# A change to a kernel

A Trainium2 kernel in raw Bass. Each change is traced through the code before it is run; then its result is given, and at the end why.

## The inputs

From the reference program:

~~~python
D_MODEL = 1024
BATCH = 1
SEQ = 512
DEPTH = 2
DEC_BATCH = 8
DEC_SEQ = 4
PAST_LEN = 4096
PAGE_SIZE = 128
HEAD_DIM = 64
GROUP_W = D_MODEL // 4
N_GH = GROUP_W // HEAD_DIM
D_MIX = 4 * GROUP_W
N_MEM = 256
XA_HEADS = 4
XA_HEAD_DIM = D_MODEL // XA_HEADS
D_FF = 4 * D_MODEL
CONV_W = 4
RGLRU_C = 8.0
RW_DECAY_RANK = D_MODEL // 16
RW_A_RANK = D_MODEL // 16
RW_GATE_RANK = D_MODEL // 8
RWKV_W = 3 * GROUP_W + RW_DECAY_RANK + RW_A_RANK + RW_GATE_RANK
MLSTM_W = 4 * GROUP_W + 2 * N_GH
RET_W = 4 * GROUP_W
RGLRU_W = 2 * GROUP_W
N_IN = MLSTM_W + RET_W + RGLRU_W + RWKV_W
CHUNK = 64
ROPE_BASE = 10000.0
ALPHA = (2.0 * DEPTH) ** 0.25
BETA = (8.0 * DEPTH) ** -0.25
LN_EPS = 1e-5
HEAD_EPS = 1e-6
RWKV_GN_EPS = 64e-5
kernel_name = 'hymba_mlstm_retnet_rglru_rwkv7_decoder_step'
F32 = jnp.float32
~~~

The reference program's inputs, by name, type and shape:

~~~text
x_prompt: float32 [1, 512, 1024]
x_sample: float32 [8, 4, 1024]
state_mlstm_C: float32 [2, 8, 4, 64, 64]
state_mlstm_n: float32 [2, 8, 4, 64]
state_mlstm_m: float32 [2, 8, 4]
state_ret: float32 [2, 8, 4, 64, 64]
state_rglru_h: float32 [2, 8, 256]
state_rglru_conv: float32 [2, 8, 3, 256]
state_rwkv_S: float32 [2, 8, 4, 64, 64]
state_rwkv_shift: float32 [2, 8, 1024]
cache_mem_k: float32 [2, 8, 256, 4, 256]
cache_mem_v: float32 [2, 8, 256, 4, 256]
mem_prompt: float32 [1, 256, 1024]
ln_in_g: float32 [1024]
ln_in_b: float32 [1024]
w_in: float32 [2, 1024, 3592]
mlstm_b_i: float32 [2, 4]
mlstm_b_f: float32 [2, 4]
mlstm_g: float32 [2, 256]
ret_g: float32 [2, 256]
conv_w: float32 [2, 4, 256]
conv_b: float32 [2, 256]
rg_w_a: float32 [2, 4, 64, 64]
rg_b_a: float32 [2, 256]
rg_w_x: float32 [2, 4, 64, 64]
rg_b_x: float32 [2, 256]
rg_lam: float32 [2, 256]
rwkv_mu: float32 [2, 1024]
rwkv_w0: float32 [2, 256]
rwkv_w2: float32 [2, 64, 256]
rwkv_a0: float32 [2, 256]
rwkv_a2: float32 [2, 64, 256]
rwkv_g2: float32 [2, 128, 256]
rwkv_k_k: float32 [2, 256]
rwkv_k_a: float32 [2, 256]
rwkv_r_k: float32 [2, 4, 64]
rwkv_lnx_g: float32 [2, 256]
rwkv_lnx_b: float32 [2, 256]
w_out: float32 [2, 1024, 1024]
ln1_g: float32 [2, 1024]
ln1_b: float32 [2, 1024]
xa_wq: float32 [2, 1024, 1024]
xa_wk: float32 [2, 1024, 1024]
xa_wv: float32 [2, 1024, 1024]
xa_wo: float32 [2, 1024, 1024]
ln2_g: float32 [2, 1024]
ln2_b: float32 [2, 1024]
w_up: float32 [2, 1024, 4096]
w_down: float32 [2, 4096, 1024]
ln3_g: float32 [2, 1024]
ln3_b: float32 [2, 1024]
~~~

## The kernel

This version passes the check below. Parts that the changes do not touch are left out, as marked.

~~~python
from contextlib import ExitStack
import concourse.bass as bass
from concourse import mybir
F32 = mybir.dt.float32
ALU = mybir.AluOpType
ACT = mybir.ActivationFunctionType
AX = mybir.AxisListType
P = 128
D = 1024
KC = D // P
DEPTH = 2
SEQ = 512
# ... lines 13 to 15 left out
NT = SEQ + NS
# ... lines 17 to 29 left out
QSCALE = HD ** -0.5
# ... lines 31 to 34 left out
EXT = 2048 + 2 * 544 + 2 * 512 + 180
# ... lines 36 to 46 left out
SLABS_IN = [(2056, 16), (2568, 20), (3080, 24), (0, 0), (512, 4), (1032, 8), (1544, 12)]
# ... lines 48 to 64 left out
    inv = (10000.0 ** (-np.arange(32, dtype=np.float32) / 32)).astype(np.float32)
# ... lines 66 to 100 left out
    sp = np.zeros((P, 2, P))
    sg = np.zeros((P, H, P))
    for h in range(H):
        for pr in range(2):
# ... lines 105 to 126 left out
    table, at, n = [], {}, 0
    for k, a in c.items():
        a = np.asarray(a, np.float32).reshape(P, -1)
        at[k] = (n, a.shape[1])
# ... lines 131 to 144 left out
    def at(self, name, n):
        self[name]
        return self.base.get(name, 0) + n
# ... lines 148 to 151 left out
    def up(self, ins, name, by=1):
        ins.then_inc(self[name], by)
        self.count[name] += by
        return self.count[name]
class Banks:
    def __init__(self, sig, psum):
        self.sig, self.psum = sig, psum
        self.uses = [0] * 8
        self.turn = {}
# ... lines 161 to 163 left out
        self.turn = {(("last",) + k if k[0] == "dt" else k): t for k, t in self.turn.items() if k[0] in ("dt", "xT")}
    def begin(self, pe, key, b):
        assert key not in self.turn, key
        if self.uses[b]:
# ... lines 168 to 173 stand in the diff
    def take(self, eng, key):
        b, n = self.turn[key]
        eng.wait_ge(self.sig[f"full{b}"], n)
        return self.psum[:, b, :]
    def give(self, ins, key):
        ins.then_inc(self.sig[f"free{self.turn[key][0]}"], 1)
    def given(self, eng, key):
        b, n = self.turn[key]
        eng.wait_ge(self.sig[f"free{b}"], n)
def build(nc, A, O, table, where):
    with ExitStack() as ctx:
        def sb(name, cols):
            return ctx.enter_context(nc.sbuf_tensor(name, [P, cols], F32))
        con = sb("con", table.shape[1])
        big = sb("big", 32 * NT)
        xT = sb("xT", KC * NT)
        xtok = sb("xtok", 5 * D)
        ring = sb("ring", 2 * KC * W512)
        tmp = sb("tmp", TMP)
        ext = sb("ext", EXT)
        sm = sb("sm", 88)
        psum = ctx.enter_context(nc.psum_tensor("psum", [P, 8, 512], F32))
        def const(name, *shape):
            a, n = where[name]
            v = con[:, a:a + n]
            if len(shape) == 2:
                v = v.rearrange("p (a b) -> p a b", a=shape[0])
            return v
        def cols(t, at, *shape):
            n = 1
            for s in shape:
                n *= s
            v = t[:, at:at + n]
            if len(shape) == 2:
                v = v.rearrange("p (a b) -> p a b", a=shape[0])
            if len(shape) == 3:
                v = v.rearrange("p (a b c) -> p a b c", a=shape[0], b=shape[1])
            if len(shape) == 4:
                v = v.rearrange("p (a b c d) -> p a b c d", a=shape[0], b=shape[1], c=shape[2])
            return v
        def z(f, n=1):
            v = big[:, f * NT:(f + n) * NT]
            return v if n == 1 else v.rearrange("p (n t) -> p n t", n=n)
        def bc(ap, shape):
            return ap.broadcast_to(shape)
        xTv = cols(xT, 0, KC, NT)
        xk = cols(xtok, 0, 5, D)
        wring = cols(ring, 0, 2, KC, W512)
# ... lines 222 to 225 left out
        ident = const("ident")
# ... lines 227 to 233 left out
        def ln_vector(v, sig, ln, T, at):
# ... lines 235 to 246 left out
            v.wait_ge(sig["v"], sig.up(v.scalar_tensor_tensor(x, x, mv[:n, T, 0:1], lnp[:n, 0, :], ALU.subtract, ALU.mult), "v"))
            v.wait_ge(sig["ln_rstd"], 5 * ln + at + 1)
            sig.up(v.scalar_tensor_tensor(x, x, rstd[:n, T:T + 1], lnp[:n, 1, :], ALU.mult, ALU.add), "ln_done")
        def ln_scalar(s, sig, ln, T, at):
# ... lines 251 to 253 left out
            s.wait_ge(sig["s"], sig.up(s.activation(r, mv[:n, T, 1:2], ACT.Ln, bias=const("eps")[:n, 3:4]), "s"))
# ... lines 255 to 290 left out
        sig = Signals(nc, ctx, "")
        bk = Banks(sig, psum)
        for l in range(DEPTH):
# ... lines 294 to 296 left out
            LN0_ORDER = (0, 1, 2, 3, 4) if l == 0 else (0, 1, 2, 4, 3)
            N_ROW_DMAS = len(ROWS) + 2
# ... lines 299 to 306 stand in the diff
                    sp.wait_ge(sig["wright"], sig.at("wright", 3))
                    bk.take(sp, (("wout", "part", 0), ("wout", 1, 3))[n - 11])
                elif n < 15:
# ... lines 310 to 349 left out
            placed = {"tmp": 0}
# ... lines 351 to 357 left out
            oc1 = cols(tmp, region("tmp", 126), 126)
# ... lines 359 to 364 stand in the diff
            wg2 = cols(tmp, region("tmp", 256), 2, P)
# ... lines 366 to 377 left out
            X5 = cols(tmp, region("tmp", 2 * NT), 2, NT)
# ... lines 379 to 389 left out
            dpad = cols(xtok, 0, 2, 2, 2, P)
# ... lines 391 to 425 left out
            HT = NT // 2
            KH = KC // 2
            T_HALVES = (slice(0, HT), slice(HT, NT))
            zx = cols(big, 0, 4, KH, HT)
            zw = cols(big, 8 * NT, 2, 4, KH, P)
            def up_blocks(u):
                c = (u % 2) * W256
                return slice(c, c + P), slice(c + P, c + 2 * P)
            def quadrants(v, pre, u, ha, hb):
                tt = v.tensor_tensor
                t1, t2 = T_HALVES
                def product(i):
                    return bk.take(v, (pre, u, i))[:, :HT]
# ... lines 439 to 456 left out
            def z_pair(pe, u):
                w = slab_pe(pe, 1 + u // 2)
                a, b = up_blocks(u)
                s_ = zw[:, u % 2]
                t1, t2 = T_HALVES
# ... lines 462 to 475 left out
            def zx_sum(v, i):
                t1, t2 = T_HALVES
                x11, x12 = xTv[:, :KH, t1], xTv[:, :KH, t2]
                x21, x22 = xTv[:, KH:, t1], xTv[:, KH:, t2]
                if i in (1, 3):
                    v.wait_ge(sig["zx"], sig.at("zx", i))
                left, right = ((x12, x11), (x22, zx[:, 0]), (x22, x12), (x21, zx[:, 1]))[i]
                sig.up(v.tensor_tensor(zx[:, i], left, right, ALU.subtract), "zx")
            def zw_sums(v, u):
                slab_wait(v, 1 + u // 2)
                w, s_ = wring[:, (1 + u // 2) % 2], zw[:, u % 2]
                a, b = up_blocks(u)
                sig.up(v.tensor_tensor(s_[:, 0], w[:, :KH, b], w[:, KH:, b], ALU.add), "zw")
                v.wait_ge(sig["zw"], sig.at("zw", 4 * u + 1))
                sig.up(v.tensor_tensor(s_[:, 1], s_[:, 0], w[:, :KH, a], ALU.subtract), "zw")
# ... lines 491 to 496 stand in the diff
            def segs(v):
# ... lines 498 to 512 left out
            def z_wait(eng, *fs):
                f = max(fs, key=ZPOS.get)
                bk.given(eng, ("z", f, 0))
                bk.given(eng, ("z", f, 1))
            def slab_wait(eng, n):
                if n < 2:
                    eng.wait_ge(sig[f"first{n}"], 16 * (l + 1))
                elif n == 17:
                    eng.wait_ge(sig["slab_up"], sig.at("slab_up", 16))
                else:
                    eng.wait_ge(sig[f"slab{n % 2}"], sig.at(f"slab{n % 2}", 16 * (n // 2 - (n > 17 and n % 2))))
            def slab_pe(pe, n):
                slab_wait(pe, n)
                return up_first if n == 17 else wring[:, n % 2, :, :]
            def after(eng, ins, name):
                eng.wait_ge(sig[name], sig.up(ins, name))
            def product(pe, key, bank, rhs, lhsT_list, parts=(0, 1)):
                n = len(lhsT_list)
                m = lhsT_list[0].shape[1]
                for part in parts:
                    c = HALVES[part][1]
                    b, w = bank + 2 * part, c.stop - c.start
                    ps = bk.begin(pe, key + (part,), b)
                    for k in range(n):
                        ins = pe.matmul(ps[:m, :w], lhsT_list[k], rhs(k)[:, c], start=(k == 0), stop=(k == n - 1))
                    bk.filled(ins, key + (part,))
            def x_product(pe, key, bank, lhsT_list, parts=(0, 1)):
                product(pe, key, bank, lambda k: xTv[:, k, :], lhsT_list, parts)
            def drain(eng, key, fn):
                for part, c in HALVES:
                    ps = bk.take(eng, key + (part,))
# ... lines 544 to 557 stand in the diff
            FILL_AB_S = 4
# ... lines 559 to 586 stand in the diff
                if l == 0:
                    pe.wait_ge(sig["ident"], 16)
# ... lines 589 to 601 left out
            def head_scalar(s, z_half):
                f0 = SLABS_IN[0][1]
                if l == 0:
                    s.preload_act_table_set(LN_EXP)
                    s.wait_ge(sig["ident"], 16)
# ... lines 607 to 629 left out
            def first_loads(sp):
# ... lines 631 to 633 left out
                sp.dma_start(con[:, :n_first], table[:, :n_first]).then_inc(sig.dma("ident"), 16)
# ... lines 635 to 643 left out
            Y = [z(f) for f in (6, 7, 14, 15, 18, 19, 20, 21)]
# ... lines 645 to 657 left out
            def wout_product(pe, p, i, bank):
                ta, tb = (slice(TILES[T][0], TILES[T][0] + P) for T in TOKEN_PAIRS[p])
                w0, w1 = wring[:, 1], wring[:, 0]
                sums = wout_left[p]
                left = {1: lambda k: Y[k][:, ta], 2: lambda k: Y[4 + k][:, ta], 4: lambda k: Y[4 + k][:, tb],
                        5: lambda k: sums[0][:, k, :], 6: lambda k: sums[1][:, k, :], 3: lambda k: sums[2][:, k, :],
                        7: lambda k: sums[3][:, k, :]}[i]
                right = {1: w0[:, 0:4], 2: w0[:, 4:8], 3: w1[:, 4:8], 4: wout_right[2], 5: wout_right[0], 6: wout_right[1], 7: w1[:, 0:4]}[i]
                pair_product(pe, "wout", p, i, bank, left, right)
            def wout_ahead(pe):
                slab_wait(pe, 11)
# ... lines 669 to 676 left out
            def wout_early(pe):
                for n in "AB":
                    pe.wait_ge(sig["y" + n], sig.at("y" + n, 1))
                slab_wait(pe, 12)
# ... lines 681 to 697 left out
            def wout_sums(v):
# ... lines 699 to 701 left out
                slab_wait(v, 11)
                slab_wait(v, 12)
# ... lines 704 to 745 left out
            with nc.Block() as block:
                @block.tensor
                def _(pe):
# ... lines 749 to 776 left out
                    pe.wait_ge(sig["small_w"], sig.at("small_w", 16 * N_SMALL_W))
# ... lines 778 to 806 left out
                    for i in range(2):
                        product(pe, ("g2", i), i % 2, lambda k: z(27)[:, :], [wg2[:, i, :]])
                    gemm(3, (3,))
# ... lines 810 to 823 stand in the diff
                        for i, pair in enumerate(((X2, X4), (z(ZK_D, 2), z(ZV_D, 2)))):
                            ps = bk.begin(pe, ("dtok", T, i), (5, 7)[i]).rearrange("p (a c) -> p a c", a=4)
                            for j in range(2):
# ... lines 827 to 838 stand in the diff
                                    tc = slice(t0 + c.start, t0 + c.stop)
                                    w = c.stop - c.start
                                    ins = pe.matmul(ps[c, pr, :, :, :w], left[:, pr, tc], dpad[:, pr, :, :, c], start=True, stop=True)
                            bk.filled(ins, ("dsc", T, i))
                        levels = (1, 2, 4, 8, 16, 32) if T < 4 else (1, 2)
                        for li, m in enumerate(levels):
                            last = m == levels[-1]
                            spare_products(pe, ("om", T, m), FILL_OM, (0, 1))
                            pe.wait_ge(sig["om"], sig.at("om", OM0[T] + li + 1))
                            ps = bk.begin(pe, ("X", T, m), 2)[:, 0:256].rearrange("p (h t) -> p h t", h=H)
                            om = OmT[:, (OM0[T] + li) % 2]
# ... lines 850 to 884 left out
                        if T < 4:
# ... lines 886 to 902 left out
                            for cc in range(2):
                                c0 = cc * 64
                                cn = 2 * T + cc
# ... lines 906 to 928 left out
                                for i in range(2):
                                    for pr in range(2):
                                        for a in range(2):
                                            r = slice(a * HD, a * HD + HD)
                                            right = SAn[c, 2 * a + pr, :] if i == 0 else Dtok[c, 3, pr, r]
# ... lines 934 to 938 left out
                                pe.wait_ge(sig["ostate"], sig.at("ostate", cn + 1))
                                for i in range(2):
                                    for pr in range(2):
                                        for a in range(2):
                                            h, r = 2 * pr + a, slice(a * HD, a * HD + HD)
                                            left = Dtok[c, 3, pr, r] if i == 0 else SAn[c, 2 * a + pr, :]
                                            ins = pe.matmul(o[r, pr, :], left, (KM, BM)[i][c, h, 1, :], start=False, stop=(i == 1),
# ... lines 946 to 951 stand in the diff
                                    for a in range(2):
# ... lines 953 to 1018 left out
                    def head_mean(pre, ht, i):
                        product(pe, (pre + "mu", i), 4 + i, lambda k: ht[:, i, :], [const("mean64")])
# ... lines 1021 to 1037 stand in the diff
                        ps = bk.begin(pe, (pre + "tr", T), bank).rearrange("p (a c) -> p a c", a=4)
                        for j, f in enumerate((zk, zk + 1, zv, zv + 1)):
                            ins = pe.transpose(ps[:n, j, :], z(f)[:, t0:t0 + n], ident)
# ... lines 1041 to 1063 left out
                    def outputs(pre, T, bank):
# ... lines 1065 to 1073 left out
                        if T == 4:
                            for pr in range(2):
                                for b in range(NB):
                                    for a in range(2):
                                        r = slice(a * HD, a * HD + HD)
                                        ins = pe.matmul(nd[r, 0, pr, TS * b:TS * b + TS], (Cs if pre == "A" else Rs)[r, pr, b, :],
                                                        q_[r, pr, a, TS * b:TS * b + TS], start=(pr == 0 and b == 0), stop=False,
                                                        skip_group_check=True)
# ... lines 1082 to 1094 left out
                        for w in widths:
                            for pr in range(2):
                                for a in range(2):
                                    left = (v_[:n, 2 * pr + a, 0:HD], const("ones")[:n, :])[w]
# ... lines 1099 to 1106 left out
                        else:
# ... lines 1108 to 1121 left out
                            for w in widths:
                                for pr in range(2):
                                    for a in range(2):
                                        r = slice(a * HD, a * HD + HD)
                                        state = (Cb[r, pr, 0:HD], nb_[r, pr, :])[w] if pre == "A" else Rb[r, pr, :]
                                        right = X2[r, pr, t0:t0 + n] if pre == "A" else qx[r, pr, :]
# ... lines 1128 to 1147 left out
                    for T in range(4):
                        outputs("B", T, 2)
                        front(T + 1)
                        spare_products(pe, ("ab", T, 1), FILL_AB[1][T][0], (3, 3))
                        key_scores("B", T + 1, 6)
                        outputs("A", T, 0)
# ... lines 1154 to 1160 stand in the diff
                    sample_state("A", 0)
                    bk.given(pe, ("Bnd", 4))
# ... lines 1163 to 1177 left out
                def _(v):
# ... lines 1179 to 1206 left out
                    def graw_rows(ps, c):
                        ts(graw[0:4, c], ps[0:4], bif[0:4, 0:1], None, ALU.add)
                        return ts(graw[32:36, c], ps[32:36], bif[32:36, 1:2], None, ALU.add)
                    def token_shift(g):
                        f0 = 20 + 4 * g
                        z_wait(v, f0 + 3)
# ... lines 1213 to 1215 left out
                        v.wait_ge(sig["oc1"], sig.up(ins, "oc1"))
# ... lines 1217 to 1221 left out
                    z_wait(v, 19)
# ... lines 1223 to 1258 left out
                    v.wait_ge(sig["zs"], sig.at("zs", 1))
# ... lines 1260 to 1277 left out
                    token_shift(1)
                    v.wait_ge(sig["zs"], sig.at("zs", 2))
# ... lines 1280 to 1285 stand in the diff
                        v.wait_ge(sig["con"], 16)
                    for i in range(2):
                        ins = v.tensor_tensor_scan(X1[:, i, :], const("keep_d"), T28[:, i, :], 0.0, ALU.mult, ALU.add)
# ... lines 1289 to 1292 left out
                    for i in range(2):
                        ins = ts(X5[:, i, :], T30[:, i, :], prm("rwkv_k_a", i), omka[:, i:i + 1], ALU.mult, ALU.add)
                    one(ins)
                    one(tt(z(ZK_D, 2), z(ZK_D, 2), X5, ALU.mult))
# ... lines 1297 to 1302 stand in the diff
                    one(tt(X2, X4, X2, ALU.mult))
                    one(tt(X4, X4, T30, ALU.mult))
                    v.wait_ge(sig["expd"], sig.at("expd", 3))
                    tt(X4, X4, X1, ALU.mult)
                    v.tensor_copy(epc[:, :, 0:8], T28[:, :, 63:SEQ:64])
                    v.tensor_copy(epc[:, :, 8:16], segs(T28)[:, :, :, 3])
# ... lines 1309 to 1320 stand in the diff
                        tt(other, other, const("sin"), ALU.mult)
                        one(tt(z(f), z(f), const("cos"), ALU.mult))
# ... lines 1323 to 1352 left out
                    def center(pre, ht):
                        for i in range(2):
                            drain(v, (pre + "mu", i), lambda ps, c: tt(ht[:, i, c], ht[:, i, c], ps, ALU.subtract))
                        sig.up(v.memset(sm[:, 82:83], 0.0), pre + "cen")
# ... lines 1357 to 1362 stand in the diff
                            bk.give(tt(dst[:n, :, :, :w], ps[:n, :, :, :w],
                                       mask[:n].unsqueeze(1).broadcast_to([n, H, 2, w]), ALU.mult), ("dsc", T, i))
                            bk.given(v, ("dsc", T, i))
                        levels = (1, 2, 4, 8, 16, 32) if T < 4 else (1, 2)
                        idb = const("ident64")[:n, :w].unsqueeze(1).broadcast_to([n, H, w])
                        for li, m in enumerate(levels):
                            if m == 1:
                                v.wait_ge(sig["om"], sig.at("om", OM0[T] + 1))
                                tt(DmT[:n, :, :w], idb, OmT[:n, OM0[T] % 2, :, :w], ALU.subtract)
                                ps = bk.take(v, ("X", T, 1))[:, 0:256].rearrange("p (h t) -> p h t", h=H)
                                bk.give(tt(Dm[:n, :, :w], idb, ps[:n, :, :w], ALU.subtract), ("X", T, 1))
                                bk.given(v, ("X", T, 1))
                                continue
                            if m != levels[-1]:
                                ps = bk.take(v, ("D", T, m))[:, 0:256].rearrange("p (h t) -> p h t", h=H)
# ... lines 1378 to 1386 stand in the diff
                                c0, cn = 64 * cc, 2 * T + cc
                                bk.take(v, ("SA", cn))
                                bk.take(v, ("SAb", cn))
                                bk.give(stt(SAn[c0:c0 + 64].rearrange("p (a q) v -> p a (q v)", a=2), psum[c0:c0 + 64, 2:4, 0:128], -1.0,
                                            UV[c0:c0 + 64].rearrange("p (a q) v -> p a (q v)", a=2), ALU.mult, ALU.subtract), ("SA", cn))
                                ps = bk.take(v, ("st", cn))[:, 0:128].rearrange("p (q v) -> p q v", q=2)
                                v.wait_ge(sig["STe"], sig.at("STe", cn + 1))
# ... lines 1394 to 1399 stand in the diff
                            rope(0)
# ... lines 1401 to 1563 left out
                    center("B", z(ZQ_B, 2))
                    decode_states("B")
# ... lines 1566 to 1571 stand in the diff
                    ps = bk.take(v, ("orow2",))
                    bk.give(v.tensor_copy(orow2[:36, :], ps[:36, :P]), ("orow2",))
                    wout_sums(v)
                @block.scalar
                def _(s):
# ... lines 1577 to 1588 left out
                    def z_half(f, half, c):
                        fn = ACT.Sigmoid if f in (6, 7) else ACT.Silu if f in (14, 15) else ACT.Copy
                        scale = QSCALE if f in (2, 3, 10, 11) else 1.0
                        ps = bk.take(s, ("z", f, half))
                        bk.give(act(z(f)[:, c], ps[:, 0:c.stop - c.start], fn, scale=scale), ("z", f, half))
                    def kv_half(n, nt):
# ... lines 1595 to 1600 left out
                        name, c = (("p_mem_k", "p_mem_v")[(n - 7) // 2]), (n - 7) % 2 * W512
                        out = O[name][bass.ds(l, 1)].rearrange("a b (t p) h d -> p (a b t) (h d)", p=P)
# ... lines 1603 to 1613 stand in the diff
                        drain(s, key, lambda ps, c: act(dst[:, c], ps, fn, **kw_))
                    head_scalar(s, z_half)
# ... lines 1616 to 1620 left out
                    z_wait(s, 19)
# ... lines 1622 to 1641 left out
                    s.wait_ge(sig["t1"], sig.at("t1", 1))
# ... lines 1643 to 1650 left out
                    s.wait_ge(sig["zs"], sig.at("zs", 2))
# ... lines 1652 to 1669 left out
                    spare_tiles("bonus")
                    for T in range(5):
                        t0, n = TILES[T]
                        for i in range(2):
# ... lines 1674 to 1679 stand in the diff
                            ps = bk.take(s, ("X", T, m))[:, 0:256].rearrange("p (h t) -> p h t", h=H)
                            w = min(n, CH)
                            bk.give(act(Xm[:n, :, :w], ps[:n, :, :w], ACT.Copy), ("X", T, m))
                        spare_tiles(("inv", T))
                        if T < 4:
# ... lines 1685 to 1690 left out
                            for cc in range(2):
                                cn = 2 * T + cc
# ... lines 1693 to 1701 left out
                            spare_tiles(("inv", T))
# ... lines 1703 to 1733 left out
                    spare_tiles(("D", 1))
# ... lines 1735 to 1743 left out
                            spare_tiles(("bc", q, pr))
# ... lines 1745 to 1760 left out
                    spare_tiles("kv")
# ... lines 1762 to 1765 left out
                def _(g):
# ... lines 1767 to 1774 left out
                    for gr in range(2):
                        if gr == 0:
                            z_wait(g, 23)
                            g.wait_ge(sig["rows"], sig.at("rows", 16 * N_ROW_DMAS))
                            bk.given(g, ("prow",))
                        else:
                            z_wait(g, 27)
# ... lines 1782 to 1801 left out
                            done(g.tensor_copy(dpad[r, :, a, 1, :n], z(ZR_D, 2)[r, :, t0:t0 + n]), "dpad")
# ... lines 1803 to 1838 left out
                def _(sp):
                    def lay(name):
                        return A[name][bass.ds(l, 1)]
                    def slab(n, src):
                        slab_read(sp, n - 2)
                        sp.dma_start(wring[:, n % 2], src).then_inc(sig.dma(f"slab{n % 2}"), 16)
# ... lines 1845 to 1873 left out
                    sp.dma_start(wgate[:, :, 0:8], gsrc).then_inc(sig.dma("small_w"), 16)
                    for i, name in enumerate(("rg_w_a", "rg_w_x")):
                        for a in range(2):
                            r = slice(a * HD, a * HD + HD)
                            src = A[name][bass.ds(l, 1)].rearrange("z (q a) i j -> a i (z q) j", a=2)[a]
                            sp.dma_start(wax[r, i, :, r], src).then_inc(sig.dma("small_w"), 16)
                    for i, name in enumerate(("rwkv_w2", "rwkv_a2")):
                        sp.dma_start(wwa[i * 64:i * 64 + 64, 2 * i:2 * i + 2, :].rearrange("p f c -> p (f c)"),
                                     A[name][bass.ds(l, 1)].rearrange("a k n -> (a k) n")).then_inc(sig.dma("small_w"), 16)
                    sp.dma_start(wg2.rearrange("p f c -> p (f c)"), A["rwkv_g2"][bass.ds(l, 1)].rearrange("a k n -> (a k) n")).then_inc(sig.dma("small_w"), 16)
                    sp.dma_start(bif[0:4, 0:1], A["mlstm_b_i"][bass.ds(l, 1)].rearrange("a h -> h a"), allow_slow_non_contiguous=True).then_inc(sig.dma("small_w"), 16)
                    sp.dma_start(bif[32:36, 1:2], A["mlstm_b_f"][bass.ds(l, 1)].rearrange("a h -> h a"), allow_slow_non_contiguous=True).then_inc(sig.dma("small_w"), 16)
# ... lines 1886 to 1894 left out
                    put("p_shift", orow1[0:8, :], lambda o: o.rearrange("a b (f p) -> (a b f) p", p=P), lambda: None)
                    put("s_shift", orow1[8:72, :], lambda o: o.rearrange("a b (f p) -> (a b f) p", p=P), lambda: None)
# ... lines 1897 to 1903 stand in the diff
                            src, dst = 32 * (q ^ 1), 32 * q
                            sp.dma_start(z((16, 28)[i], 2)[dst:dst + 32], z((ZQ_B, ZK_B)[i], 2)[src:src + 32]).then_inc(sig.dma("other"), 16)
# ... lines 1906 to 1918 left out
                    for name, dst, sem in (("state_mlstm_C", Cs, "As"), ("state_ret", Rs, "Bs")):
                        for pr in range(2):
                            src = A[name][bass.ds(l, 1), :, 2 * pr:2 * pr + 2].rearrange("a b h k v -> (h k) (a b) v")
                            sp.dma_start(dst[:, pr], src).then_inc(sig.dma(sem), 16)
# ... lines 1923 to 1955 left out
            sums = cols(tmp, 10244, 4)
            inv = cols(tmp, 10248, 4)
# ... lines 1958 to 1983 left out
            SQ = 3
# ... lines 1985 to 1989 left out
            def mlp_tensor(pe):
                def turn_down(q, pair):
                    if q < SQ:
                        bk.given(pe, ("dn", q, 0))
                        bk.given(pe, ("dn", q, 6))
                        bank = (7 * (18 + q)) % 8 if q < SQ - 1 else (1, 2, 3)[pair]
                    else:
                        bank = (4, 5, 6)[pair]
# ... lines 1998 to 2057 left out
                def first_products(q, g):
                    if g % 2 == 0:
                        slab_wait(pe, 25 + 2 * q + g // 2)
# ... lines 2061 to 2099 left out
                slab_wait(pe, 25 + 2 * SQ)
# ... lines 2101 to 2103 left out
                slab_wait(pe, 26 + 2 * SQ)
# ... lines 2105 to 2122 left out
            def mlp_vector(v):
# ... lines 2124 to 2132 left out
                def w_sum(u, i):
                    w, s_ = up_first if u < 2 else wring[:, (17 + u // 2) % 2], wsum[:, u % 2]
                    a, b = up_blocks(u)
                    if i == 0:
                        slab_wait(v, 17 + u // 2)
# ... lines 2138 to 2154 left out
                def block_sums(q, g):
# ... lines 2156 to 2165 left out
                    if g % 2 == 0:
                        slab_wait(v, 25 + 2 * q + g // 2)
# ... lines 2168 to 2266 left out
            with nc.Block() as block:
                @block.tensor
                def _(pe):
# ... lines 2270 to 2411 left out
                    slab_wait(pe, 15)
                    slab_wait(pe, 16)
# ... lines 2414 to 2458 left out
                def _(v):
# ... lines 2460 to 2492 left out
                    def qw_sums(u):
                        slab_wait(v, 13 + u // 2)
# ... lines 2495 to 2529 left out
                    def right_sums(which):
                        slab_wait(v, 15)
                        slab_wait(v, 16)
# ... lines 2533 to 2549 left out
                        sig.up(v.tensor_tensor(Pm, Pm, inv.unsqueeze(2).broadcast_to([P, H, NMEM]), ALU.mult), "P")
# ... lines 2551 to 2565 left out
                    sig.up(v.tensor_scalar(Ps, Ps, inv[:, 0:1], None, ALU.mult), "P")
# ... lines 2567 to 2744 left out
    arrays, ins, outs = {}, {}, {}
# ... lines 2746 to 2748 left out
        ins[name] = nc.dram_tensor("in_" + name, a.shape, F32, kind="ExternalInput").ap()
# ... lines 2750 to 2757 left out
~~~

## The check

Each version is built for the chip and then run in the instruction-level simulator with its race detector on. The run must end, and the outputs must be finite and agree with the reference within bounds. A version can fail by a data race, a semaphore race, a deadlock, NaN or inf, wrong values, a read of memory that it has not written, or a refusal by the build. The simulator fills memory that was never written with NaN and refuses most reads of bytes that still belong to an earlier tile. The race detector takes semaphore waits and drains, with what follows from them, as order. Queue order serves between TensorE's matmuls and transposes, except in the row-tile case below; on another engine it does not order a compute instruction's write after an earlier compute instruction's read, whatever the distance. It also counts as data races, when nothing orders them, two engines on one PSUM bank and 32-partition quadrant, reads included; two matmuls from different row tiles of one tiling mode into one bank and quadrant; and two Pool instructions in which different Q7 cores both read or both write the same 16 partitions, the cores being counted from each operand's start partition. A wait on an engine's compute instruction covers its earlier compute instructions. Most reads of SBUF or PSUM bytes last written under another tensor's name are refused, padding included.

## Change 1, to the kernel above

~~~diff
--- before.py
+++ after.py
@@ -168,6 +168,7 @@
             pe.wait_ge(self.sig[f"free{b}"], self.uses[b])
         self.uses[b] += 1
         self.turn[key] = (b, self.uses[b])
+        print('BEGIN', b, self.uses[b], key)
         return self.psum[:, b, :]
     def filled(self, ins, key):
         ins.then_inc(self.sig[f"full{self.turn[key][0]}"], 1)
@@ -299,8 +300,10 @@
             N_SMALL_W = 10
             N_OUT1 = []
             def slab_read(sp, n):
-                if n < 7:
+                if n < 4:
                     bk.take(sp, ("z", SLABS_IN[n][1] + 3, 1))
+                elif n < 7:
+                    bk.take(sp, ("zs", 2 * (n - 4) + 1, 6))
                 elif n < 11:
                     bk.take(sp, ("kv", n - 7, 1))
                 elif n < 13:
@@ -359,6 +362,7 @@
             oc2 = cols(tmp, region("tmp", 36), 36)
             orow1, orow2 = prow, prow2
             graw = cols(tmp, region("tmp", NT), NT)
+            gates_at = placed["tmp"]
             wgate = cols(tmp, region("tmp", 512), KC, 64)[:, :, 0:NS]
             wax = cols(tmp, region("tmp", 512), 2, 2, P)
             wwa = cols(tmp, region("tmp", 512), 4, P)
@@ -491,6 +495,45 @@
                 sig.up(v.tensor_tensor(s_[:, 2], w[:, :KH, a], w[:, :KH, b], ALU.subtract), "zw")
                 v.wait_ge(sig["zw"], sig.at("zw", 4 * u + 2))
                 sig.up(v.tensor_tensor(s_[:, 3], w[:, KH:, a], s_[:, 1], ALU.subtract), "zw")
+            Z_PAIRS = 6
+            zs_x = [cols(ext, 2048, KH, HT), cols(ext, 2048 + KH * HT, KH, HT), cols(tmp, gates_at, KH, HT), cols(big, 28 * NT, KH, HT)]
+            zs_w = [[cols(big, 16 * NT, KH, P), cols(big, 16 * NT + 512, KH, P), cols(tmp, gates_at + KH * HT, KH, P), cols(big, 30 * NT, KH, P)],
+                    [cols(xtok, 2560, KH, P), cols(xtok, 4608, KH, P), cols(xtok, 1536, KH, P), cols(big, 30 * NT + 512, KH, P)]]
+            def zs_scale(u):
+                return QSCALE if u == 3 else 1.0
+            def zs_x_sum(v, i):
+                t1, t2 = T_HALVES
+                x11, x12 = xTv[:, :KH, t1], xTv[:, :KH, t2]
+                x21, x22 = xTv[:, KH:, t1], xTv[:, KH:, t2]
+                if i in (1, 3):
+                    v.wait_ge(sig["zsx"], sig.at("zsx", i))
+                left, right = ((x12, x11), (x22, zs_x[0]), (x22, x12), (x21, zs_x[1]))[i]
+                sig.up(v.tensor_tensor(zs_x[i], left, right, ALU.subtract), "zsx")
+            def zs_w_sum(v, u, i):
+                w, s_ = wring[:, (4 + u // 2) % 2], zs_w[u % 2]
+                a, b = up_blocks(u)
+                if i == 0:
+                    slab_wait(v, 4 + u // 2)
+                if i in (1, 3):
+                    v.wait_ge(sig["zsw"], sig.at("zsw", 4 * u + i))
+                left, right, op = ((w[:, :KH, b], w[:, KH:, b], ALU.add), (s_[0], w[:, :KH, a], ALU.subtract),
+                                   (w[:, :KH, a], w[:, :KH, b], ALU.subtract), (w[:, KH:, a], s_[1], ALU.subtract))[i]
+                sig.up(v.tensor_tensor(s_[i], left, right, op), "zsw")
+            def zs_add(v, u, i):
+                t1, t2 = T_HALVES
+                dst = {1: z(4 + 2 * u)[:, t1], 4: z(5 + 2 * u)[:, t2], 5: z(4 + 2 * u)[:, t2]}[i]
+                ps = bk.take(v, ("zs", u, i))[:, :HT]
+                bk.given(v, ("zs", u, {1: 0, 4: 3, 5: 2}[i]))
+                bk.give(v.scalar_tensor_tensor(dst, ps, zs_scale(u), dst, ALU.mult, ALU.add), ("zs", u, i))
+            def zs_copy(s, u, i):
+                t1, t2 = T_HALVES
+                dst = {0: z(4 + 2 * u)[:, t1], 2: z(4 + 2 * u)[:, t2], 3: z(5 + 2 * u)[:, t2], 6: z(5 + 2 * u)[:, t1]}[i]
+                ps = bk.take(s, ("zs", u, i))[:, :HT]
+                bk.give(s.activation(dst, ps, ACT.Copy, scale=zs_scale(u)), ("zs", u, i))
+            def zs_gate(s, u):
+                for i in (1, 4, 5, 6):
+                    bk.given(s, ("zs", u, i))
+                sig.up(s.activation(z(4 + 2 * u, 2), z(4 + 2 * u, 2), ACT.Sigmoid if u == 1 else ACT.Silu), "zgate")
             T28 = z(28, 2)
             T30 = z(30, 2)
             HALVES = ((0, slice(0, W256)), (1, slice(W256, NT)))
@@ -544,14 +587,16 @@
                     ins = fn(ps[:, :c.stop - c.start], c)
                     bk.give(ins, key + (part,))
                     bk.given(eng, key + (part,))
-            SPARE = [(n, SLABS_IN[n][1] + i, half, k) for n in (4, 5, 6) for i in range(4) for half in range(2) for k in range(KC)]
+            SPARE = [("zs", u, i, k) for u in range(Z_PAIRS) for i in range(7) for k in range(KH)]
             Z_ITEMS = len(SPARE)
-            SPARE += [(n, None, nt, k) for n in range(7, 11) for nt in range(2) for k in range(KC)]
+            SPARE += [("kv", n, nt, k) for n in range(7, 11) for nt in range(2) for k in range(KC)]
+            GROUPS = [("zs", u, i) for u in range(Z_PAIRS) for i in range(7)] + [("kv", n, nt) for n in range(7, 11) for nt in range(2)]
             HALF_DONE = {}
+            def groups_done(at):
+                return at // KH if at < Z_ITEMS else Z_ITEMS // KH + (at - Z_ITEMS) // KC
             FILL_BONUS = 2 * KC
             FILL_OM, FILL_X, FILL_ST, FILL_SA = 2, 2, 2, 1
             FILL_4 = 4
-            KV_BANKS = (0, 3)
             FILL_D = (4, 10)
             FILL_BC = 4
             FILL_AB = (6, ((6, 4), (10, 6), (10, 6), (10, 6)))
@@ -559,28 +604,47 @@
             def spare_products(pe, point, units, banks, upto=None):
                 at = HALF_DONE.get("at", 0)
                 while at < len(SPARE) and (units > 0 if upto is None else at < upto):
-                    n, f, half, k = SPARE[at]
-                    key = ("kv", n - 7, half) if f is None else ("z", f, half)
-                    if k == 0:
-                        if half == 0 and (f is None or f == SLABS_IN[n][1]):
-                            slab_pe(pe, n)
-                        bk.begin(pe, key, banks[half] if f is not None or banks[0] == 3 else KV_BANKS[half])
-                    bank = psum[:, bk.turn[key][0], :]
-                    if f is None:
+                    kind, n, half, k = SPARE[at]
+                    if kind == "kv":
+                        key = ("kv", n - 7, half)
+                        if k == 0:
+                            if half == 0:
+                                slab_pe(pe, n)
+                            bk.begin(pe, key, banks[half])
+                        bank = psum[:, bk.turn[key][0], :]
                         ins = pe.matmul(bank, memT[:, k, half * P:(half + 1) * P], wring[:, n % 2, k, :], start=(k == 0), stop=(k == KC - 1))
+                        if k == KC - 1:
+                            bk.filled(ins, key)
                     else:
-                        c, i = HALVES[half][1], f - SLABS_IN[n][1]
-                        ins = pe.matmul(bank[:, :c.stop - c.start], wring[:, n % 2, k, i * P:(i + 1) * P], xTv[:, k, c],
-                                        start=(k == 0), stop=(k == KC - 1))
-                    if k == KC - 1:
-                        bk.filled(ins, key)
-                    units -= 2 if f is None else 1
+                        u, i = n, half
+                        key, w, s_ = ("zs", u, i), wring[:, (4 + u // 2) % 2], zs_w[u % 2]
+                        a, b = up_blocks(u)
+                        t1, t2 = T_HALVES
+                        if k == 0:
+                            if i == 0 and u % 2 == 0:
+                                slab_pe(pe, 4 + u // 2)
+                            if i in (2, 3, 4, 5):
+                                pe.wait_ge(sig["zsw"], sig.at("zsw", 4 * u + {2: 2, 3: 1, 4: 3, 5: 4}[i]))
+                            if u == 0 and i in (2, 3, 4, 6):
+                                pe.wait_ge(sig["zsx"], sig.at("zsx", {2: 2, 3: 1, 4: 3, 6: 4}[i]))
+                            bk.begin(pe, key, (u + i) % 2)
+                        left, right = ((w[:, :KH, a], xTv[:, :KH, t1]), (w[:, KH:, a], xTv[:, KH:, t1]), (s_[1], zs_x[1]), (s_[0], zs_x[0]),
+                                       (s_[2], zs_x[2]), (s_[3], xTv[:, KH:, t2]), (w[:, KH:, b], zs_x[3]))[i]
+                        ins = pe.matmul(psum[:, (u + i) % 2, :HT], left[:, k, :], right[:, k, :], start=(k == 0 and i in (0, 1, 3)),
+                                        stop=(k == KH - 1), skip_group_check=True)
+                        if k == KH - 1:
+                            bk.filled(ins, key)
+                            if i == 6:
+                                for f in (4 + 2 * u, 5 + 2 * u):
+                                    bk.turn["z", f, 0] = bk.turn["zs", u, 5]
+                                    bk.turn["z", f, 1] = bk.turn["zs", u, 6]
+                    units -= 2 if kind == "kv" else 1
                     at += 1
                 HALF_DONE["at"] = at
-                HALF_DONE[point] = at // KC
+                HALF_DONE[point] = groups_done(at)
             def finish_half(pe, point, banks, upto=0):
-                at = HALF_DONE["at"]
-                spare_products(pe, point, 0, banks, max(at + -at % KC, KC * upto))
+                at = HALF_DONE["at"] - Z_ITEMS
+                spare_products(pe, point, 0, banks, max(at + -at % KC, KC * upto) + Z_ITEMS)
             def head_tensor(pe):
                 w = slab_pe(pe, 0)
                 f0 = SLABS_IN[0][1]
@@ -810,14 +874,15 @@
                     for part in range(2):
                         bk.given(pe, ("gates", "part", part))
                     product(pe, ("gates",), 4, lambda k: graw, [const("gate_fold")])
-                    spare_products(pe, "bonus", FILL_BONUS, (0, 2))
-                    finish_half(pe, "bonus", (0, 2))
+                    pe.wait_ge(sig["oc1"], sig.at("oc1", 2))
+                    ps = bk.begin(pe, ("orow1",), 5)
+                    bk.filled(pe.transpose(ps[:126, :P], oc1[:, :], ident), ("orow1",))
+                    spare_products(pe, "bonus", FILL_BONUS, (0, 1))
                     pe.wait_ge(sig["rk"], sig.at("rk", 1))
                     for i in range(2):
-                        product(pe, ("bonus", i), i, lambda k: X5[:, i, :], [const("sum64")])
-                    pe.wait_ge(sig["oc1"], sig.at("oc1", 2))
-                    ps = bk.begin(pe, ("orow1",), 6)
-                    bk.filled(pe.transpose(ps[:126, :P], oc1[:, :], ident), ("orow1",))
+                        for part, c in HALVES:
+                            ps = bk.begin(pe, ("bonus", i, part), 2 + i if part == 0 else 4 + 2 * i)
+                            bk.filled(pe.matmul(ps[:, :c.stop - c.start], const("sum64"), X5[:, i, c], start=True, stop=True), ("bonus", i, part))
                     for T in range(5):
                         t0, n = TILES[T]
                         pe.wait_ge(sig["dfeat"], sig.at("dfeat", 1))
@@ -827,12 +892,12 @@
                                 for pr in range(2):
                                     ins = pe.transpose(ps[:n, 2 * j + pr, :], pair[j][:, pr, t0:t0 + n], ident)
                             bk.filled(ins, ("dtok", T, i))
-                        spare_products(pe, ("dpad", T), 2, (0, 1))
+                        spare_products(pe, ("dpad", T), 3, (0, 1))
                         pe.wait_ge(sig["dpad"], sig.at("dpad", 2 * (T + 1)))
                         own_chunks = CHUNKS if T < 4 else (slice(0, NS),)
                         for i, left in enumerate((X4, z(ZK_D, 2))):
                             if i:
-                                spare_products(pe, ("dsc", T), 4, (0, 1))
+                                spare_products(pe, ("dsc", T), 6, (0, 1))
                             ps = bk.begin(pe, ("dsc", T, i), (6, 4)[i]).rearrange("p (q a s t) -> p q a s t", q=2, a=2, s=2)
                             for pr in range(2):
                                 for c in own_chunks:
@@ -946,6 +1011,7 @@
                                                             skip_group_check=True)
                                 bk.filled(ins, ("o", cn))
                         else:
+                            assert HALF_DONE["at"] >= Z_ITEMS
                             ps = bk.begin(pe, ("KS",), 2)[:, 0:64].rearrange("p (q t) -> p q t", q=2)
                             for pr in range(2):
                                 for b in range(NB):
@@ -1021,17 +1087,16 @@
                     def head_variance(pre, sq, i):
                         pe.wait_ge(sig[pre + "sq"], sig.at(pre + "sq", 1))
                         product(pe, (pre + "var", i), 4 + i, lambda k: sq[:, i, :], [const("mean64")])
-                    spare_products(pe, ("D", 1), FILL_D[0], (0, 1))
+                    spare_products(pe, ("D", 1), FILL_D[0], (0, 3))
                     for i in range(2):
                         head_variance("D", X4, i)
-                    spare_products(pe, ("D", 2), FILL_D[1], (0, 1))
-                    assert HALF_DONE["at"] >= Z_ITEMS
+                    spare_products(pe, ("D", 2), FILL_D[1], (0, 3))
                     z_wait(pe, 15)
                     pe.wait_ge(sig["rowsA"], sig.at("rowsA", 1))
                     for q, r in enumerate((3, 2)):
                         for pr in range(2):
                             product(pe, ("bcA", q, pr), 4 + pr, lambda k: rows[r][:4, :], [const("sel_pair", 2, P)[:4, pr, :]])
-                            spare_products(pe, ("bc", q, pr), FILL_BC, (0, 1))
+                            spare_products(pe, ("bc", q, pr), FILL_BC, (0, 3))
                     def keys_values(pre, T, bank):
                         t0, n = TILES[T]
                         zk, zv = (ZK_A, ZV_A) if pre == "A" else (ZK_B, ZV_B)
@@ -1154,7 +1219,7 @@
                         spare_products(pe, ("ab", T, 2), FILL_AB[1][T][1], (3, 3))
                     outputs("A", 4, 0)
                     outputs("B", 4, 2)
-                    finish_half(pe, "kv", (3, 3), len(SPARE) // KC)
+                    finish_half(pe, "kv", (3, 3), (len(SPARE) - Z_ITEMS) // KC)
                     bk.given(pe, ("And", 4))
                     head_mean("A", z(ZQ_A, 2), 0)
                     head_mean("A", z(ZQ_A, 2), 1)
@@ -1280,6 +1345,10 @@
                     for i in range(2):
                         drain(v, ("kk", i), lambda ps, c: ts(kks[:, i, c], ps, 1.0e-24, None, ALU.max))
                     sig.up(v.memset(sm[:, 81:82], 0.0), "ss")
+                    zs_x_sum(v, 0)
+                    zs_x_sum(v, 1)
+                    zs_w_sum(v, 0, 0)
+                    zs_w_sum(v, 0, 1)
                     bk.given(v, ("wa", 1, 0))
                     bk.given(v, ("wa", 1, 1))
                     if l == 0:
@@ -1297,6 +1366,12 @@
                     for i in range(2):
                         ins = stt(X5[:, i, :], z(ZR_D + i), prm("rwkv_r_k", i), z(ZK_D + i), ALU.mult, ALU.mult)
                     sig.up(ins, "rk")
+                    v.wait_ge(sig["small_w"], sig.at("small_w", 16 * N_SMALL_W))
+                    drain(v, ("gates",), graw_rows)
+                    bk.take(v, ("orow1",))
+                    bk.give(v.tensor_copy(orow1[:126, :], psum[:126, 5, :P]), ("orow1",))
+                    zs_x_sum(v, 2)
+                    zs_w_sum(v, 0, 2)
                     v.wait_ge(sig["rn"], sig.at("rn", 1))
                     one(tt(X4, kkr, kks, ALU.mult))
                     v.wait_ge(sig["expd"], sig.at("expd", 1))
@@ -1309,12 +1384,25 @@
                     v.wait_ge(sig["rk"], sig.at("rk", 1))
                     tt(z(ZR_D, 2), z(ZR_D, 2), T28, ALU.mult)
                     sig.up(tt(z(ZK_D, 2), z(ZK_D, 2), X1, ALU.mult), "dfeat")
-                    v.wait_ge(sig["small_w"], sig.at("small_w", 16 * N_SMALL_W))
-                    drain(v, ("gates",), graw_rows)
+                    zs_add(v, 0, 1)
                     for i in range(2):
                         drain(v, ("bonus", i), lambda ps, c: tt(X5[:, i, c], ps, z(ZV_D + i)[:, c], ALU.mult))
-                    bk.take(v, ("orow1",))
-                    bk.give(v.tensor_copy(orow1[:126, :], psum[:126, 6, :P]), ("orow1",))
+                    zs_w_sum(v, 0, 3)
+                    zs_x_sum(v, 3)
+                    spare_add, spare_sum = [2], [4]
+                    def spare_adds(point, sums):
+                        while spare_add[0] < min(HALF_DONE[point], Z_ITEMS // KH):
+                            _, u, i = GROUPS[spare_add[0]]
+                            if i in (1, 4, 5):
+                                zs_add(v, u, i)
+                            spare_add[0] += 1
+                        while sums and spare_sum[0] < 4 * Z_PAIRS:
+                            u, i = spare_sum[0] // 4, spare_sum[0] % 4
+                            if u > 1 and spare_add[0] <= 7 * (u - 2) + 5:
+                                break
+                            zs_w_sum(v, u, i)
+                            spare_sum[0] += 1
+                            sums -= 1
                     def rope(i):
                         f, other = (ZQ_B, ZK_B)[i // 2] + i % 2, z((16, 28)[i // 2] + i % 2)
                         v.wait_ge(sig["other"], sig.at("other", 16 * 8))
@@ -1357,6 +1445,7 @@
                     for T in range(5):
                         t0, n = TILES[T]
                         mask = const("delta", 2, CH) if T < 4 else const("delta_s", 2, NS)
+                        spare_adds(("dpad", T), 0)
                         for i, dst in enumerate((BM, KM)):
                             w = min(n, CH)
                             ps = bk.take(v, ("dsc", T, i)).rearrange("p (h s t) -> p h s t", h=H, s=2)
@@ -1378,9 +1467,11 @@
                                 bk.give(tt(Dm[:n, :, :w], Dm[:n, :, :w], ps[:n, :, :w], ALU.subtract), ("D", T, m))
                             ps = bk.take(v, ("DT", T, m))[:, 0:256].rearrange("p (h t) -> p h t", h=H)
                             bk.give(tt(DmT[:n, :, :w], DmT[:n, :, :w], ps[:n, :, :w], ALU.subtract), ("DT", T, m))
+                            spare_adds(("X", T, m), 2)
                             bk.given(v, ("DT", T, m))
                         ps = bk.take(v, ("CV", T))
                         bk.give(v.tensor_copy(CV[:n].rearrange("p a b -> p (a b)"), ps[:n, 0:256]), ("CV", T))
+                        spare_adds(("inv", T), 0)
                         if T < 4:
                             bk.given(v, ("UV", T))
                             for cc in range(2):
@@ -1394,6 +1485,7 @@
                                 for pr in range(2):
                                     ins = stt(ST[:, pr, :], ps[:, pr, :], epc[:, pr, cn:cn + 1], STe[:, pr, :], ALU.mult, ALU.add)
                                 bk.give(ins, ("st", cn))
+                                spare_adds(("SA", cn), 1)
                         else:
                             bk.given(v, ("CV", T))
                             gate_signs()
@@ -1566,6 +1658,7 @@
                     for pre, q0, g0, sq, gain in (("A", ZQ_A, ZO_A, X4, "mlstm_g"), ("B", ZQ_B, ZG_B, X2, "ret_g")):
                         v.wait_ge(sig[pre + "rs"], sig.at(pre + "rs", 1))
                         one(tt(z(q0, 2), z(q0, 2), sq, ALU.mult))
+                        v.wait_ge(sig["zgate"], sig.at("zgate", 2))
                         for i in range(2):
                             ins = stt(z(g0 + i), z(q0 + i), prm(gain, i), z(g0 + i), ALU.mult, ALU.mult)
                         sig.up(ins, "y" + pre)
@@ -1603,11 +1696,13 @@
                         s.dma_start(out[:, nt, c:c + W512], kv_out[:, nt]).then_inc(sig.dma(f"kvout{nt}"), 16)
                     def spare_tiles(point):
                         while spare_read[0] < HALF_DONE[point]:
-                            n, f, half, _ = SPARE[KC * spare_read[0]]
-                            if f is None:
+                            kind, n, half = GROUPS[spare_read[0]]
+                            if kind == "kv":
                                 kv_half(n, half)
-                            else:
-                                z_half(f, half, HALVES[half][1])
+                            elif half in (0, 2, 3, 6):
+                                zs_copy(s, n, half)
+                            if (kind, n, half) == ("zs", 2, 2):
+                                zs_gate(s, 1)
                             spare_read[0] += 1
                     spare_read = [0]
                     def both(key, dst, fn, **kw_):
@@ -1674,6 +1769,9 @@
                             ps = bk.take(s, ("dtok", T, i))
                             bk.give(act(Dtok[:n, 2 * i:2 * i + 2].rearrange("p a q c -> p (a q c)"), ps[:n, :], ACT.Copy), ("dtok", T, i))
                         levels = (1, 2, 4, 8, 16, 32) if T < 4 else (1, 2)
+                        if T == 4:
+                            spare_tiles(("SA", 7))
+                            zs_gate(s, 5)
                         spare_tiles(("dsc", T))
                         for m in levels[1:]:
                             spare_tiles(("om", T, m))
@@ -1897,7 +1995,7 @@
                     put("p_conv", orow1[72:78, :], lambda o: o.rearrange("a b i (f p) -> (a b i f) p", p=P), lambda: None)
                     put("s_conv", orow1[78:126, :], lambda o: o.rearrange("a b i (f p) -> (a b i f) p", p=P), lambda: None)
                     out_slab(sp, 7)
-                    z_wait(sp, 11)
+                    z_wait(sp, 15)
                     sp.wait_ge(sig["dfeat"], sig.at("dfeat", 1))
                     for i in range(2):
                         for q in range(4):
~~~

### Trace

**Step 1. Hunks in order.**
- `Banks.begin`: a host-side `print`.
- `slab_read`: slabs 4 to 6 are released by `("zs", 2*(n-4)+1, 6)`.
- `gates_at`: marks the tmp offset where `wgate` starts.
- New `zs_*` helpers: sums in ext, tmp, big 16/28/30 and xtok; semaphores `zsx`, `zsw`, `zgate`; vector adds, scalar copies, gate activations.
- `SPARE`, `GROUPS`, `groups_done`: 6 pairs × 7 products × `KH`=4 items, then the kv items.
- `spare_products`: zs products in banks `(u + i) % 2`; kv uses `banks[half]`.
- `finish_half`: offset by `Z_ITEMS`.
- PE: orow1 moves to bank 5, ahead of the bonus fill; bonus moves to banks 2, 3, 4, 6; the dpad fill goes from 2 to 3 and the dsc fill from 4 to 6; the assert moves to KS; the D and bc fills use banks (0, 3).
- Vector: sums and adds placed by hand, then `spare_adds` at the points dpad, X, inv and SA; gates and orow1 drains move earlier; a `zgate` wait is added.
- Scalar: `spare_tiles` by group, `zs_gate`. SP: `z_wait(sp, 15)`.

**Step 2. Arithmetic.** The x sums are T1 = x12−x11, T2 = x22−T1, T3 = x22−x12 and x21−T2. The w sums are S1 = w21+w22, S2 = S1−w11, S3 = w11−w21 and S4 = w12−S2. The even chain, with `start` only at i=0, holds P1, P1+S2T2, then +S3T3, then +w22(x21−T2). The odd bank restarts at 1 and 3, and i=5 adds S4·x22 onto S1T1. The copies and adds give a,t1 = P1+P2; a,t2 = U2+S1T1+S4·x22; b,t2 = S1T1+U3; and b,t1 = chain end. All four are correct Winograd blocks.

**Step 3. Scratch over the small weights.** `zs_x[2]` takes 4·272 = 1088 columns from `gates_at`, and `zs_w[0][2]` takes 512 more, covering wgate, wax, wwa and 64 columns of wg2. Is PE finished with them? `zs_x_sum(v, 2)` follows `bk.take(v, ("orow1",))`, and PE issues that transpose after the g2 and gates products. That wait closes the visible PE readers. `zs_x[3]` and `zs_w[0][3]` reuse T28 and T30 after the dfeat products, their last printed vector readers. The contents of ext 2048 onward lie in omitted lines.

**Step 4. Other DMA.** z(16,2) and z(28,2) receive the "other" copies after `z_wait(sp, 15)`. That waits on the gives of `("zs", 5, 5)` and `("zs", 5, 6)`, so the last use of `zs_x[3]` precedes it. The change from 11 to 15 is needed and is present.

**Step 5. The bonus point.** `FILL_BONUS` = 16, so items 0 to 15 run: u=0, i=0..3.
- i=2 needs `zsw`≥2 and `zsx`≥2, both issued after the kk drain. Its begin needs scalar's copy of i=0.
- i=3 needs bank 1 freed by `zs_add(v, 0, 1)`, which follows dfeat.
- Before that add, vector needs gates and orow1, which PE filled before the fill.

No cycle appears here. `at` becomes 16, and bonus = 4 groups. Vector then drains bonus and issues `zs_w_sum(v, 0, 3)` and `zs_x_sum(v, 3)`.

**Step 6. T=0, dpad.** PE runs 3 units, items 16, 17 and 18: group 4 (i=4), k=0..2. It waits `zsw`≥3 and `zsx`≥3, both issued. Its begin on bank 0 waits for the copy of i=2, which scalar makes in `spare_tiles("bonus")`. Now `at`=19, and `HALF_DONE[("dpad", 0)]` = 19//4 = 4.

**Step 7. T=0, dsc on PE.** For `i`=0, PE fills `("dsc", 0, 0)`. For `i`=1 it first runs `spare_products(pe, ("dsc", T), 6, (0, 1))`, items 19 to 24:
- 19 completes group 4 and fills bank 0.
- 20 to 23 are i=5 in bank 1, whose previous holder i=3 was copied by scalar; `zsw`≥4 has been issued.
- 24 is group 6, k=0: `bk.begin(pe, ("zs", 0, 6), 0)`.

That begin runs `pe.wait_ge(free0, uses)`, where the uses include `("zs", 0, 4)`. Who gives that one? Scalar copies only (0, 2, 3, 6). For i=4 the give is in `zs_add(v, 0, 4)`.

**Step 8. Where does vector issue `zs_add(v, 0, 4)`?** `spare_add` starts at 2. At `spare_adds(("dpad", T), 0)` the bound is `min(4, 42)` = 4, so it passes groups 2 and 3 and stops before group 4. Next, vector loops over BM and KM, taking `("dsc", 0, 0)` and then `("dsc", 0, 1)`. The printed lines from `mask` to the end of that loop are contiguous, with no `spare_adds` between. The next call is `spare_adds(("X", T, m), 2)`, inside the levels loop.

PE begins and fills `("dsc", 0, 1)` only after its spare fill. PE therefore waits on free0 from vector's i=4 add, while vector waits on the full semaphore of the dsc 1 bank (4) before reaching that add. The cycle is closed.

**Step 9. Can something break it?** A different starting `at` would shift the items. The printed PE code puts no other fill between bonus and dpad, `spare_read` starts at 0, and vector's hand-placed add of (0, 1) with `spare_add` = [2] fits 4 groups at bonus. Scalar and Pool never give i=4. The wait is exact, since the free count advances only by gives and none is surplus. The cycle holds whatever the timing, because both engines execute their waits in program order.

**Step 10. Does a build assertion come first?** `assert HALF_DONE["at"] >= Z_ITEMS` needs 168. After bonus there are 16. Each T<4 has 3+6+12 = 21 printed units, plus fills in omitted lines, the X, ST and SA ones among them. With 2 per later level and 3 per chunk that is about 37, giving about 164 before T=4, whose 3+6+4 passes 168. The assert probably holds. On that estimate `zs_gate(s, 5)` after `("SA", 7)` is also tight: short of 42 groups there, scalar would wait on its own later copy. That would be a second hang, also in omitted counts.

**Step 11. Weighing.** The algebra and the visible scratch reuse hold up. The first fault met is the T=0 cycle: PE at `begin(("zs", 0, 6))` against vector at `take(("dsc", 0, 1))`, certain on every schedule. The added `print` changes nothing on the chip. The forecast is a hang in layer 0, found once the program runs or by whatever looks for cycles beforehand.

Verdict before the run: it deadlocks (chance of passing: 3 in 100).

### Result

The version deadlocked.

~~~text
DeadlockException: Deadlock detected!
simulate(): machine quiescent with 47 timeline(s) still parked — deadlock:
  core 0 I-3001: parked on SemWait { wait: SyncWait { sync_type: semaphore, id: 108, ant_name: Some("full4"), wait_mode: sem_ge_imm, wait_value: Some(10), wait_reg: None }, receive_overhead_ns: 7 }
  core 0 I-3917: parked on SemWait { wait: SyncWait { sync_type: semaphore, id: 100, ant_name: Some("full0"), wait_mode: sem_ge_imm, wait_value: Some(16), wait_reg: None }, receive_overhead_ns: 8 }
[cut]
~~~

## Trying a fix

Steps 7 and 8 found it. I-3001 is vector on `full4` >= 10, its take of `("dsc", 0, 1)`. I-3917 is PE on `free0` >= 16, its begin of `("zs", 0, 6)`. Vector must add group 4 between the two dsc takes. The same slip likely waits at level 1, which has no adds.

~~~diff
--- before.py
+++ after.py
@@ -1448,4 +1448,6 @@
                         spare_adds(("dpad", T), 0)
                         for i, dst in enumerate((BM, KM)):
+                            if i:
+                                spare_adds(("dsc", T), 0)
                             w = min(n, CH)
                             ps = bk.take(v, ("dsc", T, i)).rearrange("p (h s t) -> p h s t", h=H, s=2)
@@ -1456,4 +1458,5 @@
                         idb = const("ident64")[:n, :w].unsqueeze(1).broadcast_to([n, H, w])
                         for li, m in enumerate(levels):
+                            spare_adds(("om", T, m), 0)
                             if m == 1:
                                 v.wait_ge(sig["om"], sig.at("om", OM0[T] + 1))
~~~

Vector now adds groups 4 and 5 before `("dsc", 0, 1)`, so `free0` can reach 16. PE has filled both before it begins group 6. Adds at every `om` point cover the gap across level 1. Groups must still reach 42 by `("SA", 7)`, and scalar's copies inside the chunk loop rest on left-out lines; there a second hang could show. Values and scratch reuse in ext are also untested so far. Chance of passing: 57 in 100.

The patched version passed the check.

The run confirms that the cycle is gone and the outputs agree; a chip run was not made. The patch cures the fault and keeps the fills, but vector now waits for adds between its dsc takes. The `om` hunk guessed at left-out fills and no run tested it alone. "on `free0` >= 16" is false: I-3917 waits on `full0`, likely scalar's take of `("zs", 0, 6)`. If so, that group is bank 0's turn 16 and its `begin` needs only `free0` >= 15; PE's own wait is not in the printed part of the message. "must add" is too strong: a shorter dsc fill could also serve.

## Why change 1 failed

The rule comes from the code: a bank's next `begin` waits for its last `give`. Before the change scalar alone drained the z halves of the spare work, in `z_half`, so vector's dsc takes stood before none of those gives; the change made vector a giver. The Trainium skill's hang page names unsatisfiable semaphore waits as a cause of kernel hangs, so a chip would hang too (not run).

The trace in hindsight. Steps 6 to 8 decided it: the item counts and the missing vector give.

Step 10 is false in "giving about 164 before T=4". It rested on left-out fills. The patched version still runs `zs_gate(s, 5)` right after `spare_tiles(("SA", 7))` and ends, so all 42 groups, 168 items, were recorded by then. Otherwise scalar would have waited on its own later copy.

The second hang that the step thought possible therefore does not exist. The doubt about the `KS` assert is settled too, since the build had already reached simulation.

To carry over. When filler matmuls are spread between waits in a kernel with banks reused by turn, count the items to each `begin`, name the engine that gives the previous turn, and check that this give stands before that engine's first wait on work that TensorE issues after the `begin`.
